# A change to a kernel

A Trainium2 kernel in raw Bass. Each change is traced through the code before it is run; then its result is given, and at the end why.

## The inputs

From the reference program:

~~~python
D_MODEL = 1024
BATCH = 1
SEQ = 1024
DEPTH = 1
DEC_BATCH = 8
DEC_SEQ = 1
PAST_LEN = 2048
PAGE_SIZE = 128
N_META = 16
MIX_WIDTH = D_MODEL
EPS = 1e-6
HG_WIDTH = MIX_WIDTH // 2
HG_HEADS = 4
HG_DV = HG_WIDTH // HG_HEADS
HG_DK = 128
HG_QK = HG_HEADS * HG_DK
CHUNK = 128
SUB = 16
NS = CHUNK // SUB
SW_WIDTH = MIX_WIDTH - HG_WIDTH
SW_HEAD_DIM = 64
SW_HEADS = SW_WIDTH // SW_HEAD_DIM
SW_KV_HEADS = 2
SW_GROUP = SW_HEADS // SW_KV_HEADS
WINDOW = 128
SW_SCALE = SW_HEAD_DIM ** -0.5
ROPE_THETA = 10000.0
IN_SPLITS = (HG_QK, HG_QK, HG_WIDTH, HG_WIDTH,
             SW_HEADS * SW_HEAD_DIM, SW_KV_HEADS * SW_HEAD_DIM, SW_KV_HEADS * SW_HEAD_DIM)
IN_WIDTH = sum(IN_SPLITS)
PEER_HEADS = 8
N_KEYS = 128
N_EXPERTS = N_KEYS * N_KEYS
PEER_TOPK = 16
D_KEY = 128
PEER_BLOCK = 128
kernel_name = "hymba_hgrn2_swa_sink_peer_step"
F32 = jnp.float32
_drawn_inputs = setup_inputs
def setup_inputs(seed: int = 0) -> dict:
    key = jax.random.key(seed)
    ks = jax.random.split(key, 20)
    wb = min(WINDOW, PAST_LEN)
    def nrm(k, shape, scale):
        return jax.random.normal(k, shape, F32) * scale
    return {
        "x_prompt": nrm(ks[0], (BATCH, SEQ, D_MODEL), 1.0),
        "x_sample": nrm(ks[1], (DEC_BATCH, DEC_SEQ, D_MODEL), 1.0),
        "state_hgrn": nrm(ks[2], (DEPTH, DEC_BATCH, HG_HEADS, HG_DK, HG_DV), 0.5),
        "cache_k": nrm(ks[3], (DEPTH, DEC_BATCH, wb, SW_KV_HEADS, SW_HEAD_DIM), 1.0),
        "cache_v": nrm(ks[4], (DEPTH, DEC_BATCH, wb, SW_KV_HEADS, SW_HEAD_DIM), 1.0),
        "meta_tokens": nrm(ks[5], (N_META, D_MODEL), 1.0),
        "lb_logits": nrm(ks[6], (DEPTH + 1, HG_QK), 0.5),
        "norm_mix": 1.0 + nrm(ks[7], (DEPTH, D_MODEL), 0.02),
        "w_in": nrm(ks[8], (DEPTH, D_MODEL, IN_WIDTH), D_MODEL ** -0.5),
        "hgrn_norm": 1.0 + nrm(ks[9], (DEPTH, HG_HEADS, HG_DV), 0.02),
        "attn_sink": nrm(ks[10], (DEPTH, SW_HEADS), 0.5),
        "w_out": nrm(ks[11], (DEPTH, MIX_WIDTH, D_MODEL), MIX_WIDTH ** -0.5),
        "norm_ffn": 1.0 + nrm(ks[12], (DEPTH, D_MODEL), 0.02),
        "peer_wq": nrm(ks[13], (DEPTH, D_MODEL, PEER_HEADS * 2 * D_KEY), D_MODEL ** -0.5),
        "peer_keys": nrm(ks[14], (DEPTH, PEER_HEADS, 2, N_KEYS, D_KEY), D_KEY ** -0.5),
        "peer_u": nrm(ks[15], (DEPTH, N_EXPERTS, D_MODEL), D_MODEL ** -0.5),
        "peer_v": nrm(ks[16], (DEPTH, N_EXPERTS, D_MODEL), PEER_HEADS ** -0.5),
        "norm_final": 1.0 + nrm(ks[17], (D_MODEL,), 0.02),
    }
def setup_inputs(seed=0):
    import zlib
    import numpy as np
    out = dict(_drawn_inputs(seed))
    spreads = {}
    factors = {'hgrn_norm': 7.905, 'attn_sink': 34.16, 'norm_final': 23.675, 'norm_ffn': 9.876}
    for name, (base, spread) in spreads.items():
        noise = np.random.default_rng([zlib.crc32(name.encode()), seed]).standard_normal(out[name].shape)
        drawn = base * np.exp(spread * noise) if base else spread * noise
        out[name] = __import__('jax').numpy.asarray(drawn.astype(out[name].dtype))
    for name, factor in factors.items():
        out[name] = (out[name] * factor).astype(out[name].dtype)
    return out
~~~

## The kernel

This version passes the check below. Parts that the changes do not touch are left out, as marked.

~~~python
from contextlib import ExitStack
import numpy as np
import concourse.bass as bass
from concourse import mybir
F32 = mybir.dt.float32
U32 = mybir.dt.uint32
I32 = mybir.dt.int32
ALU = mybir.AluOpType
ACT = mybir.ActivationFunctionType
AX = mybir.AxisListType
P = 128
DM = 1024
KT = DM // P
NB = 8
META = 16
NS = 8
HH = 4
DK = 128
HW = HH * DK
SH = 8
KV = 2
HD = 64
GQ = SH // KV
WIN = 128
EPS = 1e-6
SCALE = HD ** -0.5
OFF_Q, OFF_F, OFF_I, OFF_G = 0, HW, 2 * HW, 3 * HW
OFF_AQ, OFF_AK = 4 * HW, 4 * HW + SH * HD
# ... lines 29 to 31 left out
PH = 8
TOPK = 16
# ... lines 34 to 41 left out
def mixer_program(nc, io):
    with ExitStack() as ctx:
        def sb(name, shape, dt=F32):
            return ctx.enter_context(nc.sbuf_tensor("a_" + name, shape, dt))
        def sem(name):
            return ctx.enter_context(nc.semaphore("a_" + name))
        def bank(name):
            return ctx.enter_context(nc.psum_tensor("a_" + name, [P, 512], F32))
# ... lines 50 to 55 left out
        sinkb = sb("sinkb", [P, SH])
        sinkc = sb("sinkc", [SH, 1])
        lbl = sb("lbl", [P, 2, HH])
# ... lines 59 to 65 stand in the diff
        wmask = sb("wmask", [P, 2 * WIN])
        ef = sb("ef", [P, HH, P])
        ff = sb("ff", [P, HH, P])
        kk = sb("kk", [P, HH, P])
        qq = sb("qq", [P, HH, P])
# ... lines 71 to 73 left out
        at = sb("at", [P, HH, P])
        eb = sb("eb", [P, HH, P])
        qb = sb("qb", [P, HH, P])
        ket = sb("ket", [P, HH, DK])
# ... lines 78 to 87 stand in the diff
        va = sb("va", [P, 2, KV * HD])
# ... lines 89 to 95 stand in the diff
        qd = sb("qd", [P, HH, NS * NS])
        qbd = sb("qbd", [P, NS, SH])
        sx = sb("sx", [SH, 6, NS])
        rn = sb("rn", [NS, NS, SH])
        vnd = sb("vnd", [NS, KV, 2, HD])
# ... lines 101 to 117 stand in the diff
        S = {n: sem(n) for n in names}
        idle = S["idle"]
# ... lines 120 to 123 left out
        def _(sp):
            sp.dma_start(xs[:], io["x_all"][0:P, :]).then_inc(x_in, 16)
# ... lines 126 to 135 left out
            for lo, hi, s in ((OFF_Q, OFF_I, w_fq), (OFF_I, IN_W, w_rest)):
                for k in range(0, KT, 2):
                    sp.dma_start(w_in[:, k:k + 2, lo:hi], w[:, k:k + 2, lo:hi]).then_inc(s, 16)
            sp.dma_start(s0[:], io["state_s"].rearrange("n k v -> k n v")).then_inc(s_in, 16)
            sp.dma_start(sel, io["sel"].rearrange("p (b c) -> p b c", b=NS)).then_inc(s_in, 16)
            sp.dma_start(kc, io["cache_k"].rearrange("b w c -> w b c")).then_inc(s_in, 16)
            for s in range(KV):
                for r in range(2):
                    sp.dma_start(v2[:, :, s, r, :], io["cache_v"].rearrange("b w c -> w b c")[:, :, s * HD:(s + 1) * HD]).then_inc(s_in, 16)
            sp.dma_start(rope[:], io["rope"][0:P].rearrange("p (a c) -> p a c", a=2)).then_inc(side_in, 16)
            sp.dma_start(wmask[:], io["wmask"][0:P, :]).then_inc(side_in, 16)
            for dst, src in (("new_k_s", "cache_k"), ("new_v_s", "cache_v")):
# ... lines 148 to 169 stand in the diff
            sp.dma_start(io["new_v_p"], va[:, 1, :]).then_inc(s_out, 16)
            sp.wait_ge(s_out, 16 * 8)
            sp.wait_ge(mix_out, 16 * (NB + 1))
            sp.wait_ge(x_in, 16 * (NB + 2))
        def sampled_pe(pe):
            pe.wait_ge(S["v_ready"], 1)
            pe.wait_ge(s_in, 16 * NS_IN)
# ... lines 177 to 187 stand in the diff
            for b in range(NS):
# ... lines 189 to 198 stand in the diff
                pe.transpose(T0[:, b * SH:(b + 1) * SH], sc[:, b, 0:WIN], ident[0:SH, 0:SH])
            pe.transpose(T1[0:NS, 0:SH], sc[:, :, WIN], ident[0:SH, 0:SH]).then_inc(S["pe_sam"], 1)
            pe.wait_ge(S["act_sam"], 3)
            pe.wait_ge(S["sam_ready"], 4 + NS)
# ... lines 203 to 210 stand in the diff
            for k in range(4):
                m = pe.transpose(T1[:, 64 + k * NS:64 + (k + 1) * NS], mixh[0:NS, k * P:(k + 1) * P], ident[0:NS, 0:NS])
            m.then_inc(S["pe_mix"], 1)
        def sampled_act(act, readout_norm):
            readout_norm(0, NS)
            act.wait_ge(S["pe_sam"], NS + 1)
            act.activation(kcT[:, 0:4, :], bank4(T0), ACT.Copy)
            act.activation(kcT[:, 4:8, :], bank4(T1), ACT.Copy).then_inc(S["act_sam"], 1)
            act.wait_ge(S["sam_ready"], 2 + NS)
            act.activation(sc, sc, ACT.Exp)
            act.activation(sx[:, 2, :], sx[:, 1, :], ACT.Exp, scale=-1.0, bias=sinkc[:]).then_inc(S["act_sam"], 1)
            act.wait_ge(S["pe_sam"], NS + 3)
            act.activation(pTs, T0[:, 0:NS * SH], ACT.Copy).then_inc(S["act_sam"], 1)
        def sampled_vector(v, mix_a):
# ... lines 225 to 229 left out
            for s in range(KV):
                lo = HD * s
                v.tensor_copy(qbd[lo:lo + HD, :, s * GQ:(s + 1) * GQ], qT[lo:lo + HD, :, 0:NS].rearrange("p j b -> p b j"))
            v.wait_ge(S["qk_ready"], 1)
# ... lines 234 to 237 left out
            for b in range(NS):
                for h in range(HH):
                    v.tensor_scalar(s0[:, b * HH + h, :], s0[:, b * HH + h, :], ff[:, h, b:b + 1], None, ALU.mult)
            v.drain()
# ... lines 242 to 255 stand in the diff
            v.tensor_scalar(sx[:, 1, :], sx[:, 0, :], sinkc[:], None, ALU.max)
            v.drain()
            v.tensor_tensor(sc, sc, sx[:, 1, :].rearrange("p (b c) -> p b c", c=1).broadcast_to([SH, NS, WIN + 1]),
# ... lines 259 to 268 left out
            v.wait_ge(S["pe_sam"], NS + 3)
            v.tensor_tensor(rn[:], T1[0:NS, 0:SH].rearrange("p (a h) -> p a h", a=1).broadcast_to([NS, NS, SH]),
                            ident[0:NS, 0:NS].rearrange("p (b a) -> p b a", a=1).broadcast_to([NS, NS, SH]), ALU.mult)\
                .then_inc(S["sam_ready"], 1)
            v.wait_ge(S["pe_sam"], NS + 4)
# ... lines 274 to 280 stand in the diff
            v.tensor_copy(sx[:, 0, :], sx[:, 1, :]).then_inc(S["mixa_ready"], 1)
        @block.tensor
        def _(pe):
            def x_transposes(t):
                pe.wait_ge(S["xn_ready"], t + 1)
                for k in range(KT):
                    m = pe.transpose((T0 if k < 4 else T1)[:, (k % 4) * P:(k % 4 + 1) * P], xn[:, k * P:(k + 1) * P], ident[:])
                m.then_inc(S["pe_xT"], 1)
            def feature_projection(out, off, done):
                for h in range(HH):
                    for k in range(KT):
                        m = pe.matmul(out[:, h * P:(h + 1) * P], w_in[:, k, off + h * P:off + (h + 1) * P], xT[:, k, :],
                                      start=(k == 0), stop=(k == KT - 1))
                m.then_inc(done, 1)
            def token_projection(out, off, width, done):
                for k in range(KT):
                    m = pe.matmul(out[:, 0:width], xT[:, k, :], w_in[:, k, off:off + width], start=(k == 0), stop=(k == KT - 1))
                m.then_inc(done, 1)
            def gram(t, g):
                if g < LEVELS:
                    pe.wait_ge(S["M_ready"], LEVELS * (t - 1) + g + 1)
                if g >= 2:
                    pe.wait_ge(S["A_ready"], GRAMS * (t - 1) + g - 1)
# ... lines 304 to 307 left out
                m.then_inc(S["pe_gram"], 1)
            def qk_transposes(t):
                pe.wait_ge(S["rot_ready"], t + 1)
# ... lines 311 to 313 left out
                m.then_inc(S["pe_qkT"], 1)
            def scores(t, n):
                if n == 0:
# ... lines 317 to 323 stand in the diff
                                      kT[lo:lo + HD, :, :].rearrange("p a c -> p (a c)"), start=True, stop=True)
                m.then_inc(S["pe_S"], 1)
            def state_products(t):
                pe.wait_ge(S["ke_ready"], t + 1)
                for h in range(HH):
# ... lines 329 to 343 stand in the diff
                    pe.wait_ge(S["p_ready"], t)
# ... lines 345 to 347 left out
                for a in range(4):
                    h, kb = 2 * n + a // 2, a % 2
                    m = pe.transpose(b[:, a * P:(a + 1) * P], sm[:, h, kb * P:(kb + 1) * P], ident[:])
                m.then_inc(S["pe_PT"], 1)
            def values(t):
                pe.wait_ge(S["pT_ready"], 4 * t)
# ... lines 354 to 360 stand in the diff
                pe.wait_ge(S["mixh_ready"], t + 1)
                for k in range(4):
                    pe.transpose(T0[:, k * P:(k + 1) * P], mixh[:, k * P:(k + 1) * P], ident[:])
                pe.wait_ge(S["mixa_ready"], t + 1)
                for k in range(4):
# ... lines 366 to 434 stand in the diff
                act.activation(eb[:], bb[:], ACT.Exp).then_inc(S["eb_ready"], 1)
                act.drain()
            def level_exp(t, g):
# ... lines 438 to 450 stand in the diff
                act.activation(qT[:], bank4(T0), ACT.Copy)
                act.activation(kT[:, 1, :], T1[:, 0:P], ACT.Copy).then_inc(S["qkT_ready"], 1)
# ... lines 453 to 463 stand in the diff
                act.activation(dd[:, 1], dd[:, 1], ACT.Exp).then_inc(S["ke_exp"], 1)
                act.wait_ge(S["pe_KET"], t + 1)
                act.activation(ket[:], bank4(T0), ACT.Copy).then_inc(S["ket_ready"], 1)
                act.drain()
            def softmax(t):
                act.wait_ge(S["m_ready"], t)
                for h in range(SH):
                    act.activation(sm[:, h, :], sm[:, h, :], ACT.Exp, bias=mx[:, 2, h:h + 1], accum_out=mx[:, 3, h:h + 1])
                act.activation(mx[:, 4, :], mx[:, 4, :], ACT.Exp).then_inc(S["p_ready"], 1)
# ... lines 473 to 481 stand in the diff
                act.drain()
                act.activation(rs[0:n, 2, :], rs[0:n, 1, :], ACT.Exp, scale=-0.5).then_inc(S["rr_ready"], 1)
                act.drain()
            def take_pT(t, n):
                act.wait_ge(S["pe_PT"], 4 * (t - 1) + n + 1)
                act.activation(pT[:, 2 * n:2 * n + 2, :, :].rearrange("p h a c -> p (h a) c"),
                               bank4(T0 if n % 2 == 0 else T1), ACT.Copy).then_inc(S["pT_ready"], 1)
                act.drain()
            def take_mix(t):
                act.wait_ge(S["pe_mix"], t + 1)
                act.wait_ge(mix_out, 16 * t)
                act.activation(mixT[:, 0:4, :], bank4(T0), ACT.Copy)
                act.activation(mixT[:, 4:8, :], bank4(T1), ACT.Copy).then_inc(S["mixT_ready"], 1)
                act.drain()
            act.preload_act_table_set("natural_log_exp_and_others")
            act.wait_ge(c_in, 16 * NC_IN)
# ... lines 498 to 531 stand in the diff
                v.wait_ge(S["r_ready"], t + 1)
# ... lines 533 to 554 stand in the diff
                v.tensor_tensor_scan(bb[:].rearrange("p h c -> p (h c)"), reset[:].rearrange("p h c -> p (h c)"),
                                     ef[:].rearrange("p h c -> p (h c)"), 0.0, ALU.mult, ALU.add).then_inc(S["b_ready"], 1)
# ... lines 557 to 561 left out
            def level_gap(t, g):
# ... lines 563 to 566 left out
                v.tensor_tensor(dr, br, mid, ALU.subtract).then_inc(S["D_ready"], 1)
                v.drain()
            def level_operands(t, g):
                v.wait_ge(S["E_ready"], LEVELS * (t - 1) + g + 1)
# ... lines 571 to 574 left out
                _, qr, _ = halves(qq[:], g)
                ml, mr, _ = halves(mm[:, g % 2], g)
                v.tensor_tensor(ml, el, kl, ALU.mult)
                v.tensor_tensor(mr, er, qr, ALU.mult).then_inc(S["M_ready"], 1)
                v.drain()
            def level_take(t, g):
                v.wait_ge(S["pe_gram"], GRAMS * (t - 1) + g + 1)
                mask = lmask[:, g:g + 1, :].broadcast_to([P, HH, P])
                if g == 0:
                    v.tensor_tensor(at[:], bank4(GB[0]), mask, ALU.mult).then_inc(S["A_ready"], 1)
                else:
                    standalone(v, idle)
                    v.copy_predicated(at[:], mask, bank4(GB[g % 2])).then_inc(S["A_ready"], 1)
# ... lines 588 to 593 stand in the diff
                o = qkr[:].rearrange("p j s c -> p (j s) c")
# ... lines 595 to 600 left out
                v.tensor_tensor(o[:, :, 0:32], rt[:, 0, :, 0:32], rt[:, 1, :, 0:32], ALU.subtract)
                v.tensor_tensor(o[:, :, 32:64], rt[:, 0, :, 32:64], rt[:, 1, :, 32:64], ALU.add).then_inc(S["rot_ready"], 1)
# ... lines 603 to 609 stand in the diff
                                               op0=ALU.mult, op1=ALU.add)
                m.then_inc(S["sm_ready"], 1)
                v.drain()
            def row_max(t):
# ... lines 614 to 619 left out
                v.tensor_tensor(mx[:, 4, :], sinkb[:], mx[:, 1, :], ALU.subtract).then_inc(S["m_ready"], 1)
# ... lines 621 to 624 left out
            def query_decay(t):
                v.wait_ge(S["eb_ready"], t)
                v.tensor_tensor(qb[:], qq[:], eb[:], ALU.mult)
                v.drain()
            def end_keys(t):
                v.wait_ge(S["ke_exp"], t + 1)
                v.tensor_tensor(dd[:, 0], kk[:], dd[:, 1], ALU.mult).then_inc(S["ke_ready"], 1)
                v.drain()
            def gate(t):
                v.wait_ge(S["eg_ready"], t + 1)
                v.tensor_scalar(gg[:, 1, :], gg[:, 0, :], 1.0, None, ALU.add)
# ... lines 636 to 642 stand in the diff
            def new_state(t):
                v.wait_ge(S["pe_dS"], t + 1)
# ... lines 645 to 657 stand in the diff
                v.drain()
            def mix_b(t):
                v.wait_ge(S["p_ready"], t)
                v.tensor_tensor(mx[:, 5, :], mx[:, 3, :], mx[:, 4, :], ALU.add)
                v.drain()
# ... lines 663 to 669 stand in the diff
                v.drain()
# ... lines 671 to 679 left out
            v.tensor_tensor(lb, lbw[:, 0, :], lbw[:, 3, :], ALU.mult)
# ... lines 681 to 686 stand in the diff
            v.memset(ef[:, :, 0:P - META], 0.0)
# ... lines 688 to 694 left out
            v.memset(dd[:, 0, :, 0:P - META], 0.0)
# ... lines 696 to 708 stand in the diff
                level_gap(t, 1)
# ... lines 710 to 712 left out
                rotate(t)
# ... lines 714 to 719 stand in the diff
                level_take(t, 2)
                mask_scores(t, 0)
                level_gap(t, 5)
# ... lines 723 to 730 stand in the diff
                level_take(t, 5)
                row_max(t)
                end_gap(t)
                query_decay(t)
# ... lines 735 to 743 stand in the diff
            return ctx.enter_context(nc.sbuf_tensor("b_" + name, shape, dt))
        def sem(name):
            return ctx.enter_context(nc.semaphore("b_" + name))
        def bank(name, n=1):
            return ctx.enter_context(nc.psum_tensor("b_" + name, [P, 512 * n], F32))
# ... lines 749 to 777 left out
        gate = sb("gate", [P, PH, TOPK])
# ... lines 779 to 781 left out
        sel = sb("sel", [NS, NS, P])
# ... lines 783 to 793 left out
        S = {n: sem(n) for n in names}
# ... lines 795 to 852 left out
        def _(pe):
# ... lines 854 to 866 left out
            def x_transposes(n):
                pe.wait_ge(S["xb_ready"], n + 1)
                for k in range(KT):
                    m = pe.transpose(O[:, k * P:(k + 1) * P], xbn[:, k * P:(k + 1) * P], ident[:])
                m.then_inc(S["pe_xbT"], 1)
# ... lines 872 to 949 left out
        def _(act):
            def norm(n):
                act.wait_ge(S["h_ready"], n + 1)
                act.wait_ge(S["xbc_ready"], n + 1)
                act.activation(xbn[:], hn[:], ACT.Square, accum_out=nrm[:, 0:1])
                act.drain()
                act.preload_act_table_set("natural_log_exp_and_others")
                act.activation(nrm[:, 1:2], nrm[:, 0:1], ACT.Ln, bias=EPS, scale=1.0 / DM)
                act.drain()
                act.activation(nrm[:, 2:3], nrm[:, 1:2], ACT.Exp, scale=-0.5).then_inc(S["r_ready"], 1)
# ... lines 960 to 973 left out
            def gate_exp(n):
                act.preload_act_table_set("natural_log_exp_and_others")
                act.wait_ge(S["gd_ready"], n + 1)
                act.activation(gate[:], gate[:], ACT.Exp).then_inc(S["ge_ready"], 1)
# ... lines 978 to 1014 left out
        def _(v):
# ... lines 1016 to 1019 left out
            def norm(n):
                v.wait_ge(S["r_ready"], n + 1)
                v.scalar_tensor_tensor(out=xbn[:], in0=hn[:], scalar=nrm[:, 2:3], in1=gffn[:], op0=ALU.mult,
                                       op1=ALU.mult).then_inc(S["xb_ready"], 1)
# ... lines 1024 to 1143 left out
def constants():
# ... lines 1145 to 1159 left out
    sel = np.zeros((NS, NS, P), np.float32)
    sel[np.arange(NS), np.arange(NS)] = 1.0
# ... lines 1162 to 1179 left out
        "x_all": np.concatenate([tile0, a["x_prompt"].reshape(NB * P, DM), sampled]),
# ... lines 1181 to 1201 left out
    io = {n: nc.dram_tensor(n, a.shape, mybir.dt.from_np(a.dtype), kind="ExternalInput").ap() for n, a in arrays.items()}
# ... lines 1203 to 1218 left out
~~~

## The check

Each version is built for the chip and then run in the instruction-level simulator with its race detector on. The run must end, and the outputs must be finite and agree with the reference within bounds. A version can fail by a data race, a semaphore race, a deadlock, NaN or inf, wrong values, a read of memory that it has not written, or a refusal by the build. The simulator fills memory that was never written with NaN and refuses most reads of bytes that still belong to an earlier tile.

## Change 1, to the kernel above

~~~diff
--- before.py
+++ after.py
@@ -59,7 +59,8 @@
         lbw = sb("lbw", [P, 4, HH])
         lb, oml = lbw[:, 2, :], lbw[:, 3, :]
         xs = sb("xs", [P, DM])
-        xn = sb("xn", [P, DM])
+        xn_all = sb("xn", [P, DM + NS])
+        xn = xn_all[:, 0:DM]
         xT = sb("xT", [P, KT, P])
         ss = sb("ss", [P, 3])
         rope = sb("rope", [P, 2, HD // 2])
@@ -78,10 +79,15 @@
         st = sb("st", [P, HH, DK])
         vv = sb("vv", [P, HW])
         gg = sb("gg", [P, 2, HW])
+        sjunk = sb("sjunk", [P, HW], mybir.dt.bfloat16)
         rs = sb("rs", [P, 3, HH])
-        mixh = sb("mixh", [P, HW])
+        sq = sb("sq", [P, HH, P])
+        qr = sb("qr", [P, HH, P])
+        vr = sb("vr", [P, KV * HD])
+        mixr = sb("mixr", [P, 2 * 10 * HD])
+        mixh, mixa = mixr[:, 0:HW], mixr[:, HW:2 * HW]
         qk = sb("qk", [P, 5, 2, HD])
-        rt = sb("rt", [P, 2, 10, HD])
+        rt = mixr[:].rearrange("p (a b c) -> p a b c", a=2, b=10)
         qkr = sb("qkr", [P, 5, 2, HD])
         qT = sb("qT", [P, 4, P])
         kT = sb("kT", [P, 2, WIN])
@@ -89,7 +95,6 @@
         sm = sb("sm", [P, SH, 2 * WIN])
         pT = sb("pT", [P, SH, 2, P])
         mx = sb("mx", [P, 6, SH])
-        mixa = sb("mixa", [P, SH * HD])
         mixT = sb("mixT", [P, KT, P])
         s0 = sb("s0", [P, NS * HH, DK])
         sel = mm[0:NS].rearrange("p a h c -> p (a h) c")
@@ -101,17 +106,18 @@
         kc = pT[:, 0:4].rearrange("p h a c -> p (h a) c")
         kcT = pT[:, 4:8].rearrange("p h a c -> p (h a) c")
         v2 = sm[:].rearrange("p h c -> p (h c)").rearrange("p (b s r d) -> p b s r d", b=NS, s=KV, r=2)
-        sc = rt[0:SH].rearrange("p a b c -> p (a b c)")[:, 0:NS * (WIN + 1)].rearrange("p (b c) -> p b c", b=NS)
+        sc = xn_all[0:SH, :].rearrange("p (b c) -> p b c", b=NS)
         pTs = qb[:].rearrange("p h c -> p (h c)")[:, 0:NS * SH]
-        T0, T1, P0, P1, P2, P3, P4, P5 = (bank(n) for n in ("T0", "T1", "P0", "P1", "P2", "P3", "P4", "P5"))
-        GB = [P0, P1]
+        T0, T1, FA, FB, G0, G1, S0, S1 = (bank(n) for n in ("T0", "T1", "FA", "FB", "G0", "G1", "S0", "S1"))
+        OO, DS, OA = S0, S1, G0
+        GB = [G0, G1]
         def bank4(b):
             return b[:].rearrange("p (h c) -> p h c", h=4)
         c_in, w_fq, w_rest = sem("c_in"), sem("w_fq"), sem("w_rest")
         x_in, side_in = sem("x_in"), sem("side_in")
         s_in, mix_out, s_out = sem("s_in"), sem("mix_out"), sem("s_out")
         names = ("r_ready xn_ready pe_xT xT_ready pe_F pe_Q pe_AQ pe_AKV pe_V pe_G ef_ready f_ready lf_ready eq_ready "
-                 "q_ready b_ready eb_ready D_ready E_ready M_ready pe_gram A_ready qk_ready rot_ready pe_qkT qkT_ready "
+                 "q_ready b_ready eb_ready D_ready E_ready M_ready pe_gram A_ready qk_ready rot_ready va_ready pe_qkT qkT_ready "
                  "v_ready eg_ready gg_ready pe_S sm_ready m_ready p_ready den_ready kd_ready ke_exp ke_ready pe_KET "
                  "ket_ready pe_dS pe_O st_ready ro_ready rr_ready mixh_ready pe_PT pT_ready pe_Oa mixa_ready pe_mix "
                  "mixT_ready lb_ready sam_ready pe_sam act_sam idle").split()
@@ -148,22 +154,28 @@
                 sp.dma_start(io[dst][:, 0:WIN - 1, :], io[src][:, 1:WIN, :]).then_inc(s_out, 16)
             sp.wait_ge(S["rot_ready"], 1)
             sp.dma_start(io["new_k_s"][:, WIN - 1, :], qkr[0:NS, 4, :, :].rearrange("p a c -> p (a c)")).then_inc(s_out, 16)
-            sp.wait_ge(S["qk_ready"], 1)
+            sp.wait_ge(S["va_ready"], 1)
             sp.dma_start(io["new_v_s"][:, WIN - 1, :], va[0:NS, 1, :]).then_inc(s_out, 16)
             sp.wait_ge(S["sam_ready"], 1 + NS)
             sp.dma_start(io["new_state_s"].rearrange("n k v -> k n v"), s0[:]).then_inc(s_out, 16)
             sp.wait_ge(S["xn_ready"], 1)
             sp.dma_start(xs[:], io["x_all"][P:2 * P, :]).then_inc(x_in, 16)
+            sp.wait_ge(S["xn_ready"], 2)
+            sp.dma_start(xs[:], io["x_all"][2 * P:3 * P, :]).then_inc(x_in, 16)
             sp.wait_ge(S["mixT_ready"], 1)
             sp.dma_start(io["mix_scratch"][NB], mixT[:]).then_inc(mix_out, 16)
-            with sp.Fori(0, NB) as i:
+            def around(i, more):
                 sp.wait_ge(S["mixa_ready"], i + 1)
                 sp.dma_start(rope[:], io["rope"][bass.ds((i + 1) * P, P), :].rearrange("p (a c) -> p a c", a=2)).then_inc(side_in, 16)
                 sp.dma_start(wmask[:], io["wmask"][bass.ds(i * P, P), :]).then_inc(side_in, 16)
-                sp.wait_ge(S["xn_ready"], i + 2)
-                sp.dma_start(xs[:], io["x_all"][bass.ds((i + 2) * P, P), :]).then_inc(x_in, 16)
+                if more:
+                    sp.wait_ge(S["xn_ready"], i + 3)
+                    sp.dma_start(xs[:], io["x_all"][bass.ds((i + 3) * P, P), :]).then_inc(x_in, 16)
                 sp.wait_ge(S["mixT_ready"], i + 2)
                 sp.dma_start(io["mix_scratch"][bass.ds(i, 1)].rearrange("a p k c -> (a p) k c"), mixT[:]).then_inc(mix_out, 16)
+            with sp.Fori(0, NB - 1) as i:
+                around(i, True)
+            around(NB - 1, False)
             sp.wait_ge(S["st_ready"], NB + 1)
             sp.dma_start(io["new_state_p"].rearrange("h p v -> p h v"), st[:]).then_inc(s_out, 16)
             sp.dma_start(io["new_k_p"], qkr[:, 4, :, :].rearrange("p a c -> p (a c)")).then_inc(s_out, 16)
@@ -177,11 +189,11 @@
             for b in range(NS):
                 if b >= 2:
                     pe.wait_ge(S["sam_ready"], b)
-                pe.matmul((P4, P5)[b % 2][:], sel[:, b, :], vv[0:NS, :], start=True, stop=True).then_inc(S["pe_sam"], 1)
+                pe.matmul((G0, G1)[b % 2][:], sel[:, b, :], vv[0:NS, :], start=True, stop=True).then_inc(S["pe_sam"], 1)
             pe.wait_ge(S["sam_ready"], 1 + NS)
             for h in range(HH):
                 for b in range(NS):
-                    m = pe.matmul(P2[0:NS, h * P:(h + 1) * P], qd[:, h, b * NS:(b + 1) * NS], s0[:, b * HH + h, :],
+                    m = pe.matmul(OO[0:NS, h * P:(h + 1) * P], qd[:, h, b * NS:(b + 1) * NS], s0[:, b * HH + h, :],
                                   start=(b == 0), stop=(b == NS - 1))
             m.then_inc(S["pe_O"], 1)
             pe.wait_ge(S["qkT_ready"], 1)
@@ -189,10 +201,9 @@
                 m = pe.transpose((T0, T1)[b // 4][:, (b % 4) * P:(b % 4 + 1) * P], kc[:, b, :], ident[:])
             m.then_inc(S["pe_sam"], 1)
             pe.wait_ge(S["act_sam"], 1)
-            pe.wait_ge(S["st_ready"], 1)
             for b in range(NS):
-                pe.matmul((P4, P5)[b // 4][0:SH, (b % 4) * P:(b % 4 + 1) * P], qbd[:, b, :], kcT[:, b, :], start=True, stop=True)
-                m = pe.matmul(P3[0:SH, b:b + 1], qbd[:, b, :], kT[:, 1, b:b + 1], start=True, stop=True)
+                pe.matmul((G0, G1)[b // 4][0:SH, (b % 4) * P:(b % 4 + 1) * P], qbd[:, b, :], kcT[:, b, :], start=True, stop=True)
+                m = pe.matmul(FB[0:SH, b:b + 1], qbd[:, b, :], kT[:, 1, b:b + 1], start=True, stop=True)
             m.then_inc(S["pe_sam"], 1)
             pe.wait_ge(S["sam_ready"], 3 + NS)
             for b in range(NS):
@@ -203,8 +214,8 @@
             for b in range(NS):
                 for s in range(KV):
                     lo = b * SH + s * GQ
-                    pe.matmul(P4[:, lo:lo + GQ], v2[:, b, s].rearrange("p r d -> p (r d)"), pTs[:, lo:lo + GQ], start=True, stop=False)
-                    m = pe.matmul(P4[:, lo:lo + GQ], vnd[:, s].rearrange("p r d -> p (r d)"), rn[:, b, s * GQ:(s + 1) * GQ],
+                    pe.matmul(G0[:, lo:lo + GQ], v2[:, b, s].rearrange("p r d -> p (r d)"), pTs[:, lo:lo + GQ], start=True, stop=False)
+                    m = pe.matmul(G0[:, lo:lo + GQ], vnd[:, s].rearrange("p r d -> p (r d)"), rn[:, b, s * GQ:(s + 1) * GQ],
                                   start=False, stop=True)
             m.then_inc(S["pe_sam"], 1)
             pe.wait_ge(S["mixh_ready"], 1)
@@ -242,14 +253,14 @@
             for b in range(NS):
                 v.wait_ge(S["pe_sam"], b + 1)
                 for h in range(HH):
-                    m = v.scalar_tensor_tensor(out=s0[:, b * HH + h, :], in0=(P4, P5)[b % 2][:, h * P:(h + 1) * P],
+                    m = v.scalar_tensor_tensor(out=s0[:, b * HH + h, :], in0=(G0, G1)[b % 2][:, h * P:(h + 1) * P],
                                                scalar=kk[:, h, b:b + 1], in1=s0[:, b * HH + h, :], op0=ALU.mult, op1=ALU.add)
                 m.then_inc(S["sam_ready"], 1)
             mix_a(0, NS)
             v.wait_ge(S["pe_sam"], NS + 2)
-            for a, b in enumerate((P4, P5)):
+            for a, b in enumerate((G0, G1)):
                 v.tensor_scalar(sc[:, 4 * a:4 * a + 4, 0:WIN], bank4(b)[0:SH], SCALE, None, ALU.mult)
-            v.tensor_scalar(sc[:, :, WIN], P3[0:SH, 0:NS], SCALE, None, ALU.mult)
+            v.tensor_scalar(sc[:, :, WIN], FB[0:SH, 0:NS], SCALE, None, ALU.mult)
             v.drain()
             v.tensor_reduce(sx[:, 0, :], sc, AX.X, ALU.max)
             v.drain()
@@ -274,7 +285,7 @@
             for r in range(2):
                 lo = HD * r
                 v.tensor_copy(mixT[lo:lo + HD, 4:8, 0:NS],
-                              P4[lo:lo + HD, 0:NS * SH].rearrange("p (b j r) -> p r j b", b=NS, r=2)[:, r])
+                              G0[lo:lo + HD, 0:NS * SH].rearrange("p (b j r) -> p r j b", b=NS, r=2)[:, r])
             v.wait_ge(S["pe_mix"], 1)
             v.tensor_copy(mixT[:, 0:4, 0:NS], T1[:, 64:64 + 4 * NS].rearrange("p (k b) -> p k b", k=4)).then_inc(S["mixT_ready"], 1)
             v.drain()
@@ -317,7 +328,7 @@
                     pe.wait_ge(S["qkT_ready"], t + 1)
                 else:
                     pe.wait_ge(S["sm_ready"], 2 * (t - 1) + 1)
-                for s, out in enumerate((P4, P5)):
+                for s, out in enumerate((S0, S1)):
                     for a in range(2):
                         lo = HD * s
                         m = pe.matmul(out[:, a * 256:(a + 1) * 256], qT[lo:lo + HD, 2 * n + a, :],
@@ -329,15 +340,14 @@
                     m = pe.transpose(T0[:, h * P:(h + 1) * P], at2[:, h, :], ident[:])
                 m.then_inc(S["pe_KET"], 1)
                 pe.wait_ge(S["ket_ready"], t + 1)
-                pe.wait_ge(S["gg_ready"], t + 1)
                 for h in range(HH):
-                    m = pe.matmul(P3[:, h * P:(h + 1) * P], ket[:, h, :], vv[:, h * P:(h + 1) * P], start=True, stop=True)
+                    m = pe.matmul(DS[:, h * P:(h + 1) * P], ket[:, h, :], vv[:, h * P:(h + 1) * P], start=True, stop=True)
                 m.then_inc(S["pe_dS"], 1)
             def readout(t):
                 pe.wait_ge(S["A_ready"], GRAMS * t)
                 for h in range(HH):
-                    pe.matmul(P2[:, h * P:(h + 1) * P], qb[:, h, :], st[:, h, :], start=True, stop=False)
-                    m = pe.matmul(P2[:, h * P:(h + 1) * P], at[:, h, :], vv[:, h * P:(h + 1) * P], start=False, stop=True)
+                    pe.matmul(OO[:, h * P:(h + 1) * P], qb[:, h, :], st[:, h, :], start=True, stop=False)
+                    m = pe.matmul(OO[:, h * P:(h + 1) * P], at[:, h, :], vv[:, h * P:(h + 1) * P], start=False, stop=True)
                 m.then_inc(S["pe_O"], 1)
             def p_transposes(t, n):
                 if n == 0:
@@ -354,7 +364,7 @@
                 for h in range(SH):
                     lo = HD * (h // GQ)
                     for kb in range(2):
-                        m = pe.matmul(P0[:, h * HD:(h + 1) * HD], pT[:, h, kb, :], va[:, kb, lo:lo + HD],
+                        m = pe.matmul(OA[:, h * HD:(h + 1) * HD], pT[:, h, kb, :], va[:, kb, lo:lo + HD],
                                       start=(kb == 0), stop=(kb == 1))
                 m.then_inc(S["pe_Oa"], 1)
             def mix_transposes(t):
@@ -366,69 +376,110 @@
                     m = pe.transpose(T1[:, k * P:(k + 1) * P], mixa[:, k * P:(k + 1) * P], ident[:])
                 m.then_inc(S["pe_mix"], 1)
             at2 = dd[:, 0]
+            def project_f(n):
+                pe.wait_ge(S["xT_ready"], n + 1)
+                feature_projection(FA, OFF_F, S["pe_F"])
+            def project_q(n):
+                feature_projection(FB, OFF_Q, S["pe_Q"])
+            def project_aq(n):
+                pe.wait_ge(S["ef_ready"], n + 1)
+                token_projection(FA, OFF_AQ, 512, S["pe_AQ"])
+            def project_akv(n):
+                pe.wait_ge(S["eq_ready"], n + 1)
+                token_projection(FB, OFF_AK, 256, S["pe_AKV"])
+            def project_v(n):
+                pe.wait_ge(S["qk_ready"], n + 1)
+                token_projection(FA, OFF_I, 512, S["pe_V"])
+            def project_g(n):
+                token_projection(FB, OFF_G, 512, S["pe_G"])
             pe.wait_ge(c_in, 16 * NC_IN)
             x_transposes(0)
-            pe.wait_ge(S["xT_ready"], 1)
             pe.wait_ge(w_fq, 64)
-            feature_projection(P0, OFF_F, S["pe_F"])
-            feature_projection(P1, OFF_Q, S["pe_Q"])
+            project_f(0)
+            project_q(0)
             pe.wait_ge(w_rest, 64)
-            token_projection(P4, OFF_AQ, 512, S["pe_AQ"])
-            token_projection(P5, OFF_AK, 256, S["pe_AKV"])
+            project_aq(0)
+            project_akv(0)
             qk_transposes(0)
-            token_projection(P2, OFF_I, 512, S["pe_V"])
-            token_projection(P3, OFF_G, 512, S["pe_G"])
+            project_v(0)
+            project_g(0)
             state_products(0)
             sampled_pe(pe)
-            with pe.Fori(1, NB + 1) as t:
-                x_transposes(t)
-                pe.wait_ge(S["xT_ready"], t + 1)
-                feature_projection(P0, OFF_F, S["pe_F"])
-                feature_projection(P1, OFF_Q, S["pe_Q"])
-                token_projection(P4, OFF_AQ, 512, S["pe_AQ"])
-                token_projection(P5, OFF_AK, 256, S["pe_AKV"])
+            x_transposes(1)
+            project_f(1)
+            pe.wait_ge(S["gg_ready"], 1)
+            project_q(1)
+            project_aq(1)
+            project_akv(1)
+            project_v(1)
+            project_g(1)
+            def tile(t, ahead):
+                if ahead:
+                    x_transposes(t + 1)
+                    pe.wait_ge(S["v_ready"], t + 1)
+                    project_f(t + 1)
                 pe.wait_ge(S["q_ready"], t + 1)
                 gram(t, 0)
                 gram(t, 1)
                 qk_transposes(t)
-                token_projection(P2, OFF_I, 512, S["pe_V"])
+                if ahead:
+                    pe.wait_ge(S["gg_ready"], t + 1)
+                    project_q(t + 1)
                 gram(t, 2)
                 gram(t, 3)
                 scores(t, 0)
-                token_projection(P3, OFF_G, 512, S["pe_G"])
+                if ahead:
+                    project_aq(t + 1)
                 gram(t, 4)
                 gram(t, 5)
                 scores(t, 1)
+                if ahead:
+                    project_akv(t + 1)
                 gram(t, 6)
                 gram(t, 7)
+                if ahead:
+                    project_v(t + 1)
+                pe.wait_ge(S["m_ready"], t)
                 state_products(t)
                 readout(t)
+                if ahead:
+                    project_g(t + 1)
                 for n in range(4):
                     p_transposes(t, n)
                 values(t)
                 mix_transposes(t)
+            with pe.Fori(1, NB) as t:
+                tile(t, True)
+            tile(NB, False)
         @block.scalar
         def _(act):
             def norm(t):
                 act.wait_ge(x_in, 16 * t + 16)
-                if not isinstance(t, int):
+                if not isinstance(t, int) or t > 0:
                     act.wait_ge(S["pe_xT"], t)
                 act.activation(xn[:], xs[:], ACT.Square, accum_out=ss[:, 0:1])
                 act.drain()
                 act.activation(ss[:, 1:2], ss[:, 0:1], ACT.Ln, bias=EPS, scale=1.0 / DM)
                 act.drain()
                 act.activation(ss[:, 2:3], ss[:, 1:2], ACT.Exp, scale=-0.5).then_inc(S["r_ready"], 1)
+                act.drain()
+            def take_xT(t):
                 act.wait_ge(S["pe_xT"], t + 1)
                 act.activation(xT[:, 0:4, :], bank4(T0), ACT.Copy)
                 act.activation(xT[:, 4:8, :], bank4(T1), ACT.Copy).then_inc(S["xT_ready"], 1)
                 act.drain()
-            def features(t):
-                act.wait_ge(S["pe_F"], t + 1)
-                act.activation(ef[:], bank4(P0), ACT.Exp, scale=-1.0).then_inc(S["ef_ready"], 1)
-                act.wait_ge(S["pe_Q"], t + 1)
-                act.activation(eb[:], bank4(P1), ACT.Exp, scale=-1.0).then_inc(S["eq_ready"], 1)
-                act.wait_ge(S["f_ready"], t + 1)
+            def forget_exp(n):
+                act.wait_ge(S["pe_F"], n + 1)
+                act.activation(ef[:], bank4(FA), ACT.Exp, scale=-1.0).then_inc(S["ef_ready"], 1)
+                act.drain()
+            def forget_log(n):
+                act.wait_ge(S["f_ready"], n + 1)
                 act.activation(ef[:], ff[:], ACT.Ln).then_inc(S["lf_ready"], 1)
+                act.drain()
+            def query_exp(n):
+                act.wait_ge(S["pe_Q"], n + 1)
+                act.activation(qr[:], bank4(FB), ACT.Copy)
+                act.activation(sq[:], bank4(FB), ACT.Exp, scale=-1.0).then_inc(S["eq_ready"], 1)
                 act.drain()
             def decay(t):
                 act.wait_ge(S["b_ready"], t)
@@ -438,13 +489,15 @@
                 act.wait_ge(S["D_ready"], LEVELS * (t - 1) + g + 1)
                 act.activation(dd[:, g % 2], dd[:, g % 2], ACT.Exp).then_inc(S["E_ready"], 1)
                 act.drain()
-            def take_qk(t):
-                act.wait_ge(S["pe_AQ"], t + 1)
+            def take_aq(n):
+                act.wait_ge(S["pe_AQ"], n + 1)
                 act.activation(qk[:, 0:4, :, :].rearrange("p j s c -> p s j c"),
-                               P4[:].rearrange("p (s j c) -> p s j c", s=2, j=4), ACT.Copy)
-                act.wait_ge(S["pe_AKV"], t + 1)
-                act.activation(qk[:, 4, :, :].rearrange("p s c -> p (s c)"), P5[:, 0:128], ACT.Copy)
-                act.activation(va[:, 1, :], P5[:, 128:256], ACT.Copy).then_inc(S["qk_ready"], 1)
+                               FA[:].rearrange("p (s j c) -> p s j c", s=2, j=4), ACT.Copy)
+                act.drain()
+            def take_akv(n):
+                act.wait_ge(S["pe_AKV"], n + 1)
+                act.activation(qk[:, 4, :, :].rearrange("p s c -> p (s c)"), FB[:, 0:128], ACT.Copy)
+                act.activation(vr[:], FB[:, 128:256], ACT.Copy).then_inc(S["qk_ready"], 1)
                 act.drain()
             def take_qkT(t):
                 act.wait_ge(S["pe_qkT"], t + 1)
@@ -453,11 +506,11 @@
                 act.drain()
             def take_v(t):
                 act.wait_ge(S["pe_V"], t + 1)
-                act.activation(vv[:], P2[:], ACT.Copy).then_inc(S["v_ready"], 1)
+                act.activation(vv[:], FA[:], ACT.Copy).then_inc(S["v_ready"], 1)
                 act.drain()
             def gate_exp(t):
                 act.wait_ge(S["pe_G"], t + 1)
-                act.activation(gg[:, 0, :], P3[:], ACT.Exp, scale=-1.0).then_inc(S["eg_ready"], 1)
+                act.activation(gg[:, 0, :], FB[:], ACT.Exp, scale=-1.0).then_inc(S["eg_ready"], 1)
                 act.drain()
             def end_decay(t):
                 act.wait_ge(S["kd_ready"], t + 1)
@@ -473,9 +526,8 @@
                 act.drain()
             def readout_norm(t, n):
                 act.wait_ge(S["pe_O"], t + 1)
-                act.wait_ge(S["gg_ready"], t + 1)
                 for h in range(HH):
-                    act.activation(gg[0:n, 0, h * P:(h + 1) * P], P2[0:n, h * P:(h + 1) * P], ACT.Square,
+                    act.activation(sjunk[0:n, h * P:(h + 1) * P], OO[0:n, h * P:(h + 1) * P], ACT.Square,
                                    accum_out=rs[0:n, 0, h:h + 1])
                 act.drain()
                 act.activation(rs[0:n, 1, :], rs[0:n, 0, :], ACT.Ln, bias=EPS, scale=1.0 / DK)
@@ -498,34 +550,65 @@
             act.wait_ge(S["lb_ready"], 1)
             act.activation(lbw[:, 0:2, :], lbw[:, 0:2, :], ACT.Exp).then_inc(S["lb_ready"], 1)
             norm(0)
-            features(0)
-            take_qk(0)
+            take_xT(0)
+            forget_exp(0)
+            query_exp(0)
+            forget_log(0)
+            take_aq(0)
+            take_akv(0)
             take_qkT(0)
             take_v(0)
             gate_exp(0)
             end_decay(0)
             sampled_act(act, readout_norm)
-            with act.Fori(1, NB + 1) as t:
-                norm(t)
-                features(t)
-                decay(t)
+            norm(1)
+            take_xT(1)
+            act.wait_ge(S["mixa_ready"], 1)
+            forget_exp(1)
+            query_exp(1)
+            forget_log(1)
+            take_aq(1)
+            take_akv(1)
+            take_v(1)
+            gate_exp(1)
+            norm(2)
+            def tile(t, ahead):
                 level_exp(t, 0)
                 level_exp(t, 1)
-                take_qk(t)
+                if ahead:
+                    take_xT(t + 1)
                 level_exp(t, 2)
+                if ahead:
+                    act.wait_ge(S["b_ready"], t)
+                    forget_exp(t + 1)
                 take_qkT(t)
                 level_exp(t, 3)
-                take_v(t)
+                if ahead:
+                    forget_log(t + 1)
                 level_exp(t, 4)
-                gate_exp(t)
+                decay(t)
+                if ahead:
+                    query_exp(t + 1)
                 level_exp(t, 5)
+                if ahead:
+                    take_aq(t + 1)
                 level_exp(t, 6)
+                if ahead:
+                    take_akv(t + 1)
                 softmax(t)
                 end_decay(t)
+                if ahead:
+                    norm(t + 2)
                 readout_norm(t, P)
+                if ahead:
+                    take_v(t + 1)
+                    gate_exp(t + 1)
                 for n in range(4):
                     take_pT(t, n)
                 take_mix(t)
+            with act.Fori(1, NB) as t:
+                tile(t, True)
+            tile(NB, False)
         @block.vector
         def _(v):
             def norm(t):
@@ -533,22 +616,27 @@
                 v.scalar_tensor_tensor(out=xn[:], in0=xs[:], scalar=ss[:, 2:3], in1=gmix[:], op0=ALU.mult,
                                        op1=ALU.mult).then_inc(S["xn_ready"], 1)
                 v.drain()
+            def forget_gate(n):
+                v.wait_ge(S["ef_ready"], n + 1)
+                v.tensor_scalar(ef[:], ef[:], 1.0, None, ALU.add)
+                v.drain()
+                v.reciprocal(ff[:], ef[:])
+                v.drain()
+                for h in range(HH):
+                    m = v.tensor_scalar(ff[:, h, :], ff[:, h, :], oml[:, h:h + 1], lb[:, h:h + 1], ALU.mult, ALU.add)
+                m.then_inc(S["f_ready"], 1)
+                v.drain()
+            def query_sigmoid(n):
+                v.wait_ge(S["eq_ready"], n + 1)
+                v.tensor_scalar(sq[:], sq[:], 1.0, None, ALU.add)
+                v.drain()
+                v.reciprocal(sq[:], sq[:])
+                v.drain()
             def features(t):
-                v.wait_ge(S["ef_ready"], t + 1)
-                v.tensor_scalar(ff[:], ef[:], 1.0, None, ALU.add)
-                v.drain()
-                v.reciprocal(kk[:], ff[:])
-                v.drain()
-                for h in range(HH):
-                    m = v.tensor_scalar(ff[:, h, :], kk[:, h, :], oml[:, h:h + 1], lb[:, h:h + 1], ALU.mult, ALU.add)
-                m.then_inc(S["f_ready"], 1)
-                v.wait_ge(S["eq_ready"], t + 1)
-                v.tensor_scalar(qq[:], eb[:], 1.0, None, ALU.add)
-                v.drain()
                 v.tensor_scalar(kk[:], ff[:], -1.0, 1.0, ALU.mult, ALU.add)
-                v.reciprocal(qb[:], qq[:])
-                v.drain()
-                v.tensor_tensor(qq[:], qb[:], bank4(P1), ALU.mult).then_inc(S["q_ready"], 1)
+                v.tensor_tensor(qq[:], sq[:], qr[:], ALU.mult).then_inc(S["q_ready"], 1)
+                v.wait_ge(S["qk_ready"], t + 1)
+                v.tensor_copy(va[:, 1, :], vr[:]).then_inc(S["va_ready"], 1)
                 v.drain()
             def cumulate(t):
                 v.wait_ge(S["lf_ready"], t + 1)
@@ -588,6 +676,8 @@
                 v.drain()
             def rotate(t):
                 v.wait_ge(S["qk_ready"], t + 1)
+                if not isinstance(t, int) or t > 0:
+                    v.wait_ge(S["pe_mix"], t)
                 v.wait_ge(side_in, 32 * t + 32)
                 x = qk[:].rearrange("p j s c -> p (j s) c")
                 lo, hi = x[:, :, 0:32], x[:, :, 32:64]
@@ -603,7 +693,7 @@
                 v.drain()
             def mask_scores(t, n):
                 v.wait_ge(S["pe_S"], 2 * (t - 1) + n + 1)
-                for s, b in enumerate((P4, P5)):
+                for s, b in enumerate((S0, S1)):
                     h = GQ * s + 2 * n
                     m = v.scalar_tensor_tensor(out=sm[:, h:h + 2, :], in0=b[:].rearrange("p (a c) -> p a c", a=2), scalar=SCALE,
                                                in1=wmask[:].rearrange("p (a c) -> p a c", a=1).broadcast_to([P, 2, 2 * WIN]),
@@ -636,7 +726,7 @@
                 v.drain()
                 v.reciprocal(gg[:, 0, :], gg[:, 1, :])
                 v.drain()
-                v.tensor_tensor(gg[:, 1, :], gg[:, 0, :], P3[:], ALU.mult)
+                v.tensor_tensor(gg[:, 1, :], gg[:, 0, :], FB[:], ALU.mult)
                 v.drain()
                 v.tensor_tensor(gg[:, 1, :], gg[:, 1, :], gnorm[:], ALU.mult).then_inc(S["gg_ready"], 1)
                 v.drain()
@@ -645,13 +735,13 @@
                 v.wait_ge(S["pe_O"], t + 1)
                 for h in range(HH):
                     m = v.scalar_tensor_tensor(out=st[:, h, :], in0=st[:, h, :], scalar=eb[:, h, P - 1:P],
-                                               in1=P3[:, h * P:(h + 1) * P], op0=ALU.mult, op1=ALU.add)
+                                               in1=DS[:, h * P:(h + 1) * P], op0=ALU.mult, op1=ALU.add)
                 m.then_inc(S["st_ready"], 1)
                 v.drain()
             def mix_a(t, n):
                 v.wait_ge(S["rr_ready"], t + 1)
                 for h in range(HH):
-                    m = v.scalar_tensor_tensor(out=mixh[0:n, h * P:(h + 1) * P], in0=P2[0:n, h * P:(h + 1) * P],
+                    m = v.scalar_tensor_tensor(out=mixh[0:n, h * P:(h + 1) * P], in0=OO[0:n, h * P:(h + 1) * P],
                                                scalar=rs[0:n, 2, h:h + 1], in1=gg[0:n, 1, h * P:(h + 1) * P],
                                                op0=ALU.mult, op1=ALU.mult)
                 m.then_inc(S["mixh_ready"], 1)
@@ -663,7 +753,7 @@
                 v.reciprocal(mx[:, 0, :], mx[:, 5, :])
                 v.drain()
                 v.wait_ge(S["pe_Oa"], t)
-                v.tensor_tensor(mixa[:].rearrange("p (h c) -> p h c", h=SH), P0[:].rearrange("p (h c) -> p h c", h=SH),
+                v.tensor_tensor(mixa.rearrange("p (h c) -> p h c", h=SH), OA[:].rearrange("p (h c) -> p h c", h=SH),
                                 mx[:, 0, :].rearrange("p (h c) -> p h c", c=1).broadcast_to([P, SH, HD]), ALU.mult).then_inc(S["mixa_ready"], 1)
                 v.tensor_copy(kT[:, 0, :], kT[:, 1, :])
                 v.tensor_copy(va[:, 0, :], va[:, 1, :])
@@ -681,6 +771,8 @@
             v.drain()
             v.tensor_scalar(oml, lb, -1.0, 1.0, ALU.mult, ALU.add)
             norm(0)
+            forget_gate(0)
+            query_sigmoid(0)
             features(0)
             v.wait_ge(S["lf_ready"], 1)
             v.memset(bb[:], 0.0)
@@ -696,13 +788,17 @@
             v.tensor_tensor(dd[:, 0, :, P - META:P], kk[:, :, P - META:P], dd[:, 1, :, P - META:P], ALU.mult).then_inc(S["ke_ready"], 1)
             gate(0)
             v.wait_ge(S["pe_dS"], 1)
-            v.tensor_copy(st[:], bank4(P3)).then_inc(S["st_ready"], 1)
+            v.tensor_copy(st[:], bank4(DS)).then_inc(S["st_ready"], 1)
             v.wait_ge(S["qkT_ready"], 1)
             v.tensor_copy(kT[:, 0, :], kT[:, 1, :])
             v.tensor_copy(va[:, 0, :], va[:, 1, :])
             sampled_vector(v, mix_a)
-            with v.Fori(1, NB + 1) as t:
-                norm(t)
+            norm(1)
+            forget_gate(1)
+            query_sigmoid(1)
+            gate(1)
+            norm(2)
+            def tile(t, ahead):
                 features(t)
                 cumulate(t)
                 level_gap(t, 0)
@@ -714,6 +810,8 @@
                 level_take(t, 0)
                 level_gap(t, 3)
                 level_operands(t, 2)
+                if ahead:
+                    forget_gate(t + 1)
                 level_take(t, 1)
                 level_gap(t, 4)
                 level_operands(t, 3)
@@ -723,8 +821,9 @@
                 level_operands(t, 4)
                 level_take(t, 3)
                 level_gap(t, 6)
+                if ahead:
+                    query_sigmoid(t + 1)
                 level_operands(t, 5)
-                gate(t)
                 level_take(t, 4)
                 mask_scores(t, 1)
                 level_operands(t, 6)
@@ -735,9 +834,16 @@
                 level_take(t, 6)
                 level_take(t, 7)
                 end_keys(t)
+                if ahead:
+                    norm(t + 2)
                 new_state(t)
                 mix_a(t, P)
+                if ahead:
+                    gate(t + 1)
                 mix_b(t)
+            with v.Fori(1, NB) as t:
+                tile(t, True)
+            tile(NB, False)
 def peer_program(nc, io):
     with ExitStack() as ctx:
         def sb(name, shape, dt=F32):
~~~

### Trace

1. The diff, hunk by hunk.
 - Allocation: `xn_all` is [P, 1032]. New buffers are `sjunk` (bf16), `sq`, `qr` and `vr`. `mixr` holds `mixh`, `mixa` and `rt`. `sc` moves into `xn_all`.
 - Banks: `T0 T1 FA FB G0 G1 S0 S1`, with `OO, DS, OA = S0, S1, G0`. `va_ready` is new.
 - SP: waits `va_ready`; an xs load of tile 2 is added; `around` loads tile i+3.
 - Sampled part: banks renamed; the wait on `st_ready` goes.
 - PE: `project_*` helpers, and a tile body that runs x_transposes and projections for t+1.
 - ACT: `norm` is split from `take_xT`; tile t holds `norm(t + 2)` and the t+1 evictions; `readout_norm` squares into `sjunk`.
 - DVE: `forget_gate`, `query_sigmoid`, `gate` and `norm` run ahead; `rotate` waits `pe_mix`.

2. Does it fit in SBUF? Printed tensors add to about 98,144 bytes per partition. `w_in` is 8*2816*4 = 90,112. Six further names on the six lines 50 to 55 would be `w_in`, `ident`, `lmask`, `reset`, `gmix` and `gnorm`, so about 12,800 besides `w_in`. `mm`, `dd` and `bb` give 10,240. The estimate is 211,296 against about 212,800, after growth of 32+1024+2048+2048+512-4096 = 1568. The hidden shapes are inferred, so this suggests a fit without proving one.

3. Is `sc` in xn safe? 8*129 = 1032 matches the width. DVE first writes it after `pe_sam` NS+2, which PE issues after x_transposes(0). ACT overwrites it in norm(1), after its wait for `pe_sam` NS+3, when PE has transposed it. Closed.

4. Do `mixh`, `mixa` and `rt` clash? rotate(t) writes `rt` only after `v.wait_ge(S["pe_mix"], t)`, and mix_transposes(t-1), or for t = 1 the sampled part's mix transposes, makes that count t. mix_a(t) and mix_b(t) follow rotate(t) on the same engine, behind the `v.drain()` that ends it. Closed for t = 1, middle and 8.

5. Can features(1) overwrite `va[:, 1]` under the new_v_s DMA? SP issues the tile 1 xs load after that DMA on the same queue; ACT norm(1) waits x_in 32, and DVE features(1) follows r_ready 2. The Trainium skill's DMA page says a later descriptor's completion on a queue implies that earlier ones have finished reading. The 128-partition load covers all engines. That suffices for a read.

6. Counts of x loads: tiles 0, 1, 2, then i = 0..6 give 3..9, so 10 in all, matching `16 * (NB + 2)`. norm(9), in tile 7, waits x_in 160 and pe_xT 9; x_transposes 0..8 give 9. They agree.

7. FA and FB. F(t+1) into FA waits v_ready t+1, AQ waits ef_ready, V waits qk_ready. Q(t+1) into FB waits gg_ready t+1, after gate(t) read it; AKV waits eq_ready; G follows the qk_ready wait. In the sampled part FB is written after sam_ready 1+NS, which DVE gives after gate(0), so the removed `st_ready` wait is not missed: DS now sits in S1, which the sampled part does not touch.

8. S0, S1 and G0. readout writes OO after `m_ready` t, which follows mask_scores(t,1) reading S0. values writes G0 after `A_ready` GRAMS*t was waited in readout. scores(t,0) follows rot_ready t+1, which DVE issues after mix_a(t-1) and new_state(t-1). These hold.

9. Deadlock in tile 1? PE needs xn_ready 3: ACT norm(2) needs x_in 48, which SP issues after xn_ready 2. ef_ready 3 needs b_ready 1 and pe_F 3; f_ready 3 follows; pe_Q 3 follows gg_ready 2 from gate(1); m_ready 1 needs sm_ready 2. The printed waits can each be met.

10. T0 and T1: who orders x_transposes(t+1) after ACT's read of the mix transposes? The function still has one wait:
 `pe.wait_ge(S["xn_ready"], t + 1)`.
 In the old body, norm(t) came after `take_mix(t-1)` in ACT's stream, so r_ready, hence xn_ready, implied that T0 and T1 had been read.
 In the new ACT tile, `norm(t + 2)` stands before `readout_norm(t, P)`, the take_pT calls and `take_mix(t)`.

11. Run it for tile 1. ACT norm(3) gives r_ready 4; DVE norm(3), before new_state(1), gives xn_ready 4. Later PE runs mix_transposes(1): it writes T0 from `mixh`, waits mixa_ready 2, writes T1 and increments `pe_mix` to 2. ACT take_mix(1) waits `pe_mix` 2 and then reads `bank4(T0)` and `bank4(T1)`, giving mixT_ready 2.
 PE's next instruction is tile 2's x_transposes(3), waiting xn_ready 4. mixh_ready 2, from mix_a(1) after norm(3) on DVE, was already waited, so that count is met. PE writes T0 at once, while ACT is only now starting to copy T0.

12. Is there another order? No printed PE wait names mixT_ready; the v_ready wait comes after the transposes. The loops are per engine, and no barrier is printed. For tile 1 itself T0 is safe: norm(2) follows take_xT(1). For t = 2..7 the gap recurs. At t = 8 there is no x_transposes, and gram(8,0) needs M_ready from level_exp(8,0), which follows take_mix(7), before qk_transposes writes T0.

13. What does it do? TensorE writes and ScalarE reads the same bank and quadrants with nothing between them. The Trainium skill's PSUM page states that two engines in one bank and quadrant at once collide, and that readers mostly get wrong data. It would also put x values into mixT, but the missing order itself comes first.

14. Other suspicions: `qr` inside level_operands is a local name, so features still sees the buffer. `gg[:, 0]` in gate_exp(t+1) is guarded by pe_G, behind gg_ready. The `accum_out` of the `sjunk` square remains fp32.

15. Weighing: no earlier failure was found through tile 1. From tile 2 on, the T0/T1 overwrite has no ordering on any schedule, and the timing makes the overlap nearly direct. The forecast is a data race on T0 between x_transposes(3) and take_mix(1), ahead of any wrong value; space is a small remaining doubt.

Verdict before the run: it fails with a data race (chance of passing: 4 in 100).

### Result

The version failed with a data race.

~~~text
PsumBankConflict: PSUM bank conflict (core 0): Activation READ(a_T0) and the earlier PE WRITE(a_T0) both use PSUM bank 0, partitions 0-31, and nothing orders them: the earlier instruction is PE instruction #539 and engine Activation is only synchronized with PE instructions through #535.
Prior Instruction I-521 :  PE Matmult out=[dt.float32@a_T0_set+384:[[512, 128], [1, 128]]] in=[dt.float32@a_ident_set:[[128, 128], [1, 128]], dt.float32@a_xn_set+384:[[1032, 128], [1, 128]]] start_tensor_calc=True stop_tensor_calc=True is_transpose=True tile_size=(128, 128) tile_position=(0, 0) 
Current Instruction I-1192 : ACT Activation wait:S[a_mix_out]>=R[Activation_tmp_1189] out=[dt.float32@a_mixT_set:[[1024, 128], [1, 512]]] in=[dt.float32@a_T0_set:[[512, 128], [1, 512]], 0, 1, 0] func=ActivationFunctionType.Copy 
~~~

## Trying a fix

Steps 10 and 11 found this. PE #539, I-521, is `x_transposes(t + 1)` at k = 3 (offset 384 in `xn` and T0); ACT I-1192, waiting on `a_mix_out`, is the first copy of `take_mix`. ACT knows PE only through #535, which fits the last mix transpose, four instructions earlier.

~~~diff
--- before.py
+++ after.py
@@ -416,4 +416,5 @@
             def tile(t, ahead):
                 if ahead:
+                    pe.wait_ge(S["mixT_ready"], t)
                     x_transposes(t + 1)
                     pe.wait_ge(S["v_ready"], t + 1)
~~~

The sampled part makes `mixT_ready` 1 and `take_mix(t-1)` makes it t, so PE holds T0 and T1 until both are read. The next increment needs `pe_mix` t+1, behind this wait, so it cannot race. `take_mix(t-1)` needs only earlier transposes and stores, which closes no cycle. `x_transposes(1)` is ordered by `xn_ready` 2. No space is added; a fault in later tiles or left-out lines remains the risk. Chance of passing: 88 in 100.

The patched version passed the check.

The run confirms that `pe.wait_ge(S["mixT_ready"], t)` orders the T0 and T1 copies before the next x transposes, and that no later fault was hidden; the patched version was not run on a chip. The patch cures the fault. At t = 1 the wait repeats an order that `xn_ready` 2 already gives. It gives up the overlap of those transposes with `take_mix(t-1)`, while keeping the rest of the pipelining. Inside x_transposes, a wait for n - 1 from n = 2 on would serve too.

## Why change 1 failed

A PSUM bank may be rewritten, in the quadrants that another engine reads, only after that reader's completion has reached the writer. After the change `xn_ready` proves that `xn` is full and says nothing of `take_mix(t-1)`'s read of the bank. In the original kernel it did both jobs: ACT ran norm(t) after take_mix(t-1), so the count also showed that the bank had been read.

A chip would be harmed (not run): the skill's PSUM page says that such accesses collide and return wrong data, and a late read would take x values.

The trace in hindsight. The forecast before the first run was right, and steps 10 and 11 decided it. By count the failing trip is likely t = 1 against the start of tile 2: 330 PE instructions come before tile 1 and tile 1 adds 205, taking four per gram and five per qk_transposes from left-out lines. Step 2 rested on inferred shapes of left-out tensors; since the version was built and ran, the doubt about space is settled. The failing run stopped at the T0 pair, so the orders closed in steps 3 to 9 are supported for later tiles by the patched version, which keeps those lines and passed. That includes step 5, where a read by an earlier DMA is ordered before a later DMA's write on the same ring.

To carry over. When a step that leads to a semaphore is hoisted ahead, check whether that semaphore also carried, through engine program order, the proof that a shared buffer, here a PSUM bank, had been read by an instruction that the step used to follow.
